# A change to a kernel

A Trainium2 kernel in raw Bass. Each change is traced through the code before it is run; then its result is given, and at the end why.

## The inputs

From the reference program:

~~~python
D_MODEL = 1024
BATCH = 1
SEQ = 256
DEPTH = 2
N_HEADS = 8
N_KV_HEADS = 2
HEAD_DIM = 64
ATTN_WIDTH = N_HEADS * HEAD_DIM
KV_WIDTH = N_KV_HEADS * HEAD_DIM
WINDOW = 128
BLOCK = 128
ROPE_DIM = HEAD_DIM // 4
ROPE_THETA = 500000.0
CONV_WIDTH = D_MODEL - ATTN_WIDTH
CONV_K = 3
MIX_WIDTH = ATTN_WIDTH + CONV_WIDTH
IN_WIDTH = ATTN_WIDTH + 2 * KV_WIDTH + 3 * CONV_WIDTH
SPLITS = (ATTN_WIDTH, ATTN_WIDTH + KV_WIDTH, ATTN_WIDTH + 2 * KV_WIDTH,
          ATTN_WIDTH + 2 * KV_WIDTH + CONV_WIDTH, ATTN_WIDTH + 2 * KV_WIDTH + 2 * CONV_WIDTH)
N_EXPERT_GROUPS = 4
EXPERTS_PER_GROUP = 8
N_EXPERTS = N_EXPERT_GROUPS * EXPERTS_PER_GROUP
TOP_K = 2
D_EXPERT = 512
MOE_BLOCK = 256
EPS = 1e-6
NEG_INF = -1e30
N_MIXERS = 2
D_FF = 2816
POOL_WINDOWS = (2, 4, 8, 16)
N_POOL_GROUPS = 4
POOL_GROUP = D_MODEL // N_POOL_GROUPS
N_HEADS_2 = 16
HEAD_DIM_2 = D_MODEL // N_HEADS_2
N_KV_GROUPS = 4
HEADS_PER_GROUP = N_HEADS_2 // N_KV_GROUPS
ROPE_DIM_2 = HEAD_DIM_2 // 4
def setup_inputs(seed=0):
    out = dict(first_inputs(seed))
    for name, value in second_inputs(seed + 1).items():
        if name != "x":
            out[name + "_2"] = value
    return out
def setup_inputs(seed=0):
    import zlib
    import numpy as np
    out = dict(_drawn_inputs(seed))
    spreads = {}
    factors = {'attn_sink': 8.0,
     'norm_conv_out': 2.841,
     'b_router_group': 18.464,
     'b_router_expert': 14.942,
     'nsa_cmp_pos_k_2': 7.785,
     'norm_attn_out': 3.454,
     'norm_ffn': 3.694}
    for name, (base, spread) in spreads.items():
        noise = np.random.default_rng([zlib.crc32(name.encode()), seed]).standard_normal(out[name].shape)
        drawn = base * np.exp(spread * noise) if base else spread * noise
        out[name] = __import__('jax').numpy.asarray(drawn.astype(out[name].dtype))
    for name, factor in factors.items():
        out[name] = (out[name] * factor).astype(out[name].dtype)
    return out
~~~

## The kernel

This version passes the check below. Parts that the changes do not touch are left out, as marked.

~~~python
from contextlib import ExitStack
import numpy as np
import concourse.bass as bass
from concourse import mybir
F32 = mybir.dt.float32
F32R = mybir.dt.float32r
I32 = mybir.dt.int32
ALU = mybir.AluOpType
ACT = mybir.ActivationFunctionType
AX_X = mybir.AxisListType.X
P = 128
SEQ, D = 256, 1024
TT = SEQ // P
KT = D // P
EPS = 1e-6
DH = 64
SCALE = DH ** -0.5
BIG = 1e30
NE, NG = 32, 4
DE = 512
CAP = 64
PAIRS = NE // 2
MORE = SEQ // CAP - 1
FAR = 1e4
FF = 2816
NCMP = 15
ROPE = 16
THETA = 500000.0
# ... lines 29 to 38 stand in the diff
_at = 0
for _n, _w in (("ident", P), ("upper", P), ("ones", P), ("fold", CAP), ("iota", CAP), ("tie", NG + NE), ("rope_c", TT * ROPE),
# ... lines 41 to 44 left out
def constants():
    c = np.zeros((P, N_CONSTS), np.float32)
    def put(name, a):
        lo, hi = CONSTS[name]
# ... lines 49 to 81 left out
class Follow:
    def __init__(self, step=None):
        self.step, self.n, self.p, self.per = step, {}, None, {}
    def past(self, sem, k=1):
        self.n[sem.name] = (sem, self.n.get(sem.name, (sem, 0))[1] + k)
    def to(self, sem, k=1):
        self.past(sem, k)
        v = self.n[sem.name][1]
        if self.p is not None:
            v = self.p * self.per[sem.name] + (v - self.per[sem.name] * self.first)
        return v
    def after(self, sem, k):
        return self.n.get(sem.name, (sem, 0))[1] + k
    def enter(self, p, per, first=0):
        self.p, self.per, self.first = p, {s.name: k for s, k in per.items()}, first
        self.was = {k: v for k, v in self.n.items()}
    def leave(self, passes):
        got = {k: v[1] - self.was.get(k, (0, 0))[1] for k, v in self.n.items()}
        got = {k: v for k, v in got.items() if v}
        want = {k: v for k, v in self.per.items() if v}
        assert got == want, (got, want)
        for k, v in got.items():
            self.n[k] = (self.n[k][0], self.n[k][1] + v * (passes - 1))
        self.p = None
def build(nc, a, out, stages):
    ctx = ExitStack()
    with ctx:
        def sb(name, shape, dt=F32):
            return ctx.enter_context(nc.sbuf_tensor(name, shape, dt))
        def sem(name):
            return ctx.enter_context(nc.semaphore(name))
        PS = ctx.enter_context(nc.psum_tensor("PS", [P, 8, 512], F32))
        ring = sb("ring", [P, RING, 4096])
        x = sb("x", [P, TT, D])
        hp = sb("hp", [P, TT, D])
# ... lines 117 to 122 stand in the diff
        split = nc.alloc_sbuf_tensor_at("split", [P, SPLIT, 2, HALF], F32R, offset=work_at)
        S_COLS = SPLIT * 2 * HALF
        hid = nc.alloc_sbuf_tensor_at("hid", [P, 4, 2 * CAP], F32R, offset=work_at + 4 * S_COLS)
        H_COLS = 4 * 2 * CAP
        hT_high = nc.alloc_sbuf_tensor_at("hT_high", [P, KT, SEQ], F32R, offset=hT_at)
        hT_low = nc.alloc_sbuf_tensor_at("hT_low", [P, KT, SEQ], F32R, offset=work_at + 4 * S_COLS)
        ffn_hid = nc.alloc_sbuf_tensor_at("ffn_hid", [P, 2, 2, SEQ], F32R,
                                          offset=work_at + 4 * (S_COLS + KT * SEQ))
        xs = nc.alloc_sbuf_tensor_at("xs", [P, 2, KT, 2 * CAP], F32R, offset=hT_at)
        gT = sb("gT", [P, 9, KT])
        cw = sb("cw", [P, 2, 3, 4])
        gaT = sb("gaT", [P, 2, 4])
        gcT = sb("gcT", [P, 2, 4])
# ... lines 136 to 150 stand in the diff
        ident, upper, ones = const("ident"), const("upper"), const("ones")
        ss, root, rstd = small[:, 0:2], small[:, 2:4], small[:, 4:6]
# ... lines 153 to 166 left out
        S = Fields()
        S.set_up = sem("set_up")
        S.const_loaded = sem("const_loaded")
        S.x_loaded = sem("x_loaded")
        S.mix_param_loaded = sem("mix_param_loaded")
        S.param_loaded = sem("param_loaded")
        S.means_loaded = sem("means_loaded")
        S.x_stored = sem("x_stored")
        S.dve_step = sem("dve_step")
        S.act_step = sem("act_step")
        S.x_ready = sem("x_ready")
        S.root_ready = sem("root_ready")
        S.h_ready = sem("h_ready")
        S.hT_psum = sem("hT_psum")
        S.hT_even = sem("hT_even")
        S.hT_odd = sem("hT_odd")
        S.projected = sem("projected")
        S.act_took = sem("act_took")
        S.dve_took = sem("dve_took")
        S.turned_q = sem("turned_q")
        S.q_turned_act = sem("q_turned_act")
        S.q_turned_dve = sem("q_turned_dve")
        S.scored = sem("scored")
        S.masked = sem("masked")
        S.maxed = sem("maxed")
        S.exped = sem("exped")
        S.turned = sem("turned")
        S.turned_taken = sem("turned_taken")
        S.valued = sem("valued")
        S.o_taken = sem("o_taken")
        S.conv_gain = sem("conv_gain")
        S.conv_ss = sem("conv_ss")
        S.conv_root = sem("conv_root")
        S.ya_root = sem("ya_root")
        S.ya_psum = sem("ya_psum")
        S.yaT_ready = sem("yaT_ready")
        S.half_done = sem("half_done")
        S.acc_done = sem("acc_done")
        S.routed = sem("routed")
        S.gate_e = sem("gate_e")
        S.gate_exp = sem("gate_exp")
        S.marked = sem("marked")
        S.ranked = sem("ranked")
        S.flag_ready = sem("flag_ready")
        S.moe_added = sem("moe_added")
        S.ffn_high = sem("ffn_high")
        S.ffn_low = sem("ffn_low")
        S.ffn_used = sem("ffn_used")
        S.ffn_silu = sem("ffn_silu")
        S.ffn_step = sem("ffn_step")
        S.ffn_h = sem("ffn_h")
        S.hT_low = sem("hT_low")
        S.scaled = sem("scaled")
        S.z_built = sem("z_built")
        S.z_pos = sem("z_pos")
        S.hidden = sem("hidden")
        S.hc_ready = sem("hc_ready")
        S.compressed = sem("compressed")
        S.kc_ready = sem("kc_ready")
        S.cscored = sem("cscored")
        S.csub = sem("csub")
        S.cexp = sem("cexp")
        S.p_ready = sem("p_ready")
        S.p_turned = sem("p_turned")
        S.pT_ready = sem("pT_ready")
        S.cvalued = sem("cvalued")
        S.o_first = sem("o_first")
        S.gB_loaded = [sem(f"gB_loaded{i}") for i in range(2)]
        S.loaded = [sem(f"ring_loaded{i}") for i in range(RING)]
        def expert_sems(tag, loaded=None):
# ... lines 237 to 242 stand in the diff
            s.x_made = sem(f"x_made_{tag}")
            s.gu_taken = sem(f"gu_taken_{tag}")
# ... lines 245 to 251 stand in the diff
            s.onehot = sem(f"onehot_{tag}")
            s.onehot_g = sem(f"onehot_g_{tag}")
            s.step = sem(f"step_{tag}")
            s.loaded = loaded or [sem(f"ring_loaded{i}_{tag}") for i in range(RING)]
            return s
        M = expert_sems("moe", S.loaded)
        OV = {l: expert_sems(f"more{l}") for l in range(2) if f"moe{l}" in stages}
# ... lines 259 to 277 left out
        MB = mixer_views()
        def moe_views():
            c = Carve(S_COLS + H_COLS)
            b = Fields()
# ... lines 282 to 289 stand in the diff
            b.posv = c(TT, MORE * NE + 2)
            b.gatev = c(TT, MORE * NE + 2)
# ... lines 292 to 295 left out
            b.oh1, b.oh2, b.mk = c(TT, NE), c(TT, NE), c(TT, NE)
# ... lines 297 to 302 stand in the diff
            b.sF = c(2, SEQ)
            return b
# ... lines 305 to 310 stand in the diff
            b.qnT, b.qrT = c(8, SEQ), c(8, SEQ)
# ... lines 312 to 334 left out
        def z_view(s, g, r, h):
            src = PS[DH * (g % 2):DH * (g % 2 + 1), s, (g // 2) * SEQ:(g // 2 + 1) * SEQ]
            src = src.rearrange("p (n j r) -> p r j n", j=8, r=2)[:, r, :, h:h + NCMP]
# ... lines 338 to 353 left out
        def half_of(first, b, kind):
# ... lines 355 to 358 left out
            src = ring[:, r, 0:KT * width].rearrange("p (k n) -> p k n", k=KT)
            return src[:, :, (b % 2) * BLOCK:(b % 2 + 1) * BLOCK], r
# ... lines 361 to 381 stand in the diff
            def wide(src, lo, hi, used, k):
                load(cols(0, KT, hi - lo), src[:, lo:hi].rearrange("(p k) n -> p k n", k=KT), used, k)
# ... lines 384 to 386 left out
            def expert_src(l, e, which):
                if which == "down":
                    return a["w_expert_down"][l, e].rearrange("(f p) n -> p f n", p=P)
                return a["w_expert_" + which][l, e].rearrange("(p k) n -> p k n", k=KT)
            PAIR = (("gate", 0), ("up", 0), ("gate", 1), ("down", 0), ("up", 1), ("down", 1))
            def pair_loads(l, s, e0, wait, ff):
                for j, (which, e) in enumerate(PAIR):
# ... lines 394 to 430 stand in the diff
            def ffn_loads(i, j):
# ... lines 432 to 448 left out
            sp.dma_start(x[:, :, :], a["x"][0].rearrange("(t p) d -> p t d", p=P)).then_inc(S.x_loaded, 16)
# ... lines 450 to 466 left out
        gains = []
        def gain_list():
            g2 = a["norm_gains_2"]
            src = {"moe0": [a["norm_ffn"][0]], "moe1": [a["norm_ffn"][1]], "final": [a["norm_final"]],
# ... lines 471 to 473 left out
        gains = gain_list()
        N_PARAMS = [0, 0]
        @block.gpsimd
        def _(pool):
            w = Follow()
            def par(dst, src, first=False):
                pool.dma_start(dst, src).then_inc(S.mix_param_loaded if first else S.param_loaded, 16)
                N_PARAMS[0 if first else 1] += 16
            with nc.allow_non_contiguous_dma(reason="small parameters, transposed"):
# ... lines 483 to 491 left out
                for l in range(2):
# ... lines 493 to 495 left out
                    par(rbias[:, l, NG:], a["b_router_expert"][l].partition_broadcast(P))
                mixer_params(1)
# ... lines 498 to 504 stand in the diff
                for s, name in enumerate(("nsa_cmp_pos_k_2", "nsa_cmp_pos_v_2")):
# ... lines 506 to 512 stand in the diff
                if i + 1 < len(gains) and st < stages.index("pool") <= gains[i + 1][0] if "pool" in stages else False:
# ... lines 514 to 520 stand in the diff
            n = [0]
# ... lines 522 to 603 left out
            def mixer(l):
# ... lines 605 to 628 left out
                for part in range(2):
# ... lines 630 to 638 left out
                    src = MB.yaT if part else MB.yc
                    wv = view(slot(), 4, D)
                    for t in range(TT):
                        for h in range(2):
                            for c in range(4):
                                last = pe.matmul(PS[:, 4 * part + 2 * t + h, :], src[:, c, t * P:(t + 1) * P],
                                                 wv[:, c, h * 512:(h + 1) * 512], start=(c == 0), stop=(c == 3))
# ... lines 646 to 654 stand in the diff
                            last = pe.matmul(PS[:, 4 + b, (k % 4) * P:(k % 4 + 1) * P],
                                             hp[:, t, k * P:(k + 1) * P], EB.OH[:, t, :],
                                             start=(t == 0), stop=(t == 1))
                    last.then_inc(s.gathered, 1)
# ... lines 659 to 664 stand in the diff
                                last = pe.matmul(PS[:, 4 + m, :], xs[:, e, 4 * h + k, :], wv[:, k, :],
# ... lines 666 to 668 left out
                def turn_sums():
                    for m in range(2):
                        for ft in range(4):
                            lo = (4 * m + ft) * CAP
                            last = pe.matmul(PS[:, 6, lo:lo + CAP], EB.gu[:, m, ft * P:(ft + 1) * P], const("fold"),
                                             start=True, stop=True)
                    last.then_inc(s.gu_turned, 1)
# ... lines 676 to 681 stand in the diff
                                for c in range(2):
                                    last = pe.matmul(PS[:, 6 + c, :], hid[:, 2 * h + k, :],
                                                     wv[:, k, c * 512:(c + 1) * 512],
                                                     start=(h == 0 and k == 0 and part == 0),
# ... lines 686 to 708 stand in the diff
                        for t in range(TT):
# ... lines 710 to 712 left out
                    pe.wait_ge(s.gu_taken, f.to(s.gu_taken, 2))
                    turn_sums()
                    wide_sums(1, 0, 4)
                    pe.wait_ge(s.g_taken, f.to(s.g_taken))
                    pe.wait_ge(s.h_made, f.to(s.h_made))
                    down(6)
                    wide_sums(1, 1, 8)
                    combine(0)
                    pe.wait_ge(s.gu_taken, f.to(s.gu_taken, 2))
# ... lines 722 to 732 stand in the diff
                for t in range(TT):
                    for k in range(KT):
                        last = pe.matmul(PS[:, 4, t * 64:t * 64 + NG + NE], hT[:, k, t * P:(t + 1) * P],
                                         wr[:, l, k, :], start=(k == 0), stop=(k == KT - 1))
                last.then_inc(S.routed, 1)
                pe.wait_ge(S.marked, w.to(S.marked))
                pe.matmul(PS[:, 5, 0:NE], upper, EB.mk[:, 0, :], start=True, stop=True)
                pe.matmul(PS[:, 5, NE:2 * NE], ones, EB.mk[:, 0, :], start=True, stop=False)
                pe.matmul(PS[:, 5, NE:2 * NE], upper, EB.mk[:, 1, :], start=False, stop=True)
# ... lines 742 to 756 stand in the diff
                    bank = 4 + 2 * (b % 2) + (kind == "up")
# ... lines 758 to 767 left out
                def down(b):
                    pe.wait_ge(S.ffn_low, w.to(S.ffn_low))
                    pe.wait_ge(S.ffn_h, w.to(S.ffn_h))
                    for ft in range(2):
                        for t in range(TT):
                            for hpart, part in ((0, 0), (0, 1), (1, 0)):
                                wv = split[:, buffer_of(b, "down"), part, :].rearrange("p (k n) -> p k n", k=2)
                                for c in range(2):
                                    last = pe.matmul(PS[:, 2 * t + c, :], ffn_hid[:, hpart, ft, t * P:(t + 1) * P],
                                                     wv[:, ft, c * 512:(c + 1) * 512], start=False, stop=False,
                                                     skip_group_check=True)
# ... lines 779 to 795 left out
                for k in range(LOADS["ffn"]):
# ... lines 797 to 803 stand in the diff
                            pe.wait_ge(S.h_ready, w.to(S.h_ready))
# ... lines 805 to 915 left out
        def _(act):
# ... lines 917 to 919 left out
            def copy(o, i):
                return act.activation(o, i, ACT.Copy)
# ... lines 922 to 972 left out
            def mixer(l):
# ... lines 974 to 993 left out
                copy(MB.kT[:, 0, :], PS[:, 7, 0:SEQ]).then_inc(S.q_turned_act, 1)
# ... lines 995 to 1008 left out
                for c in range(4):
                    if c % 2 == 0:
                        act.wait_ge(S.ya_psum, w.to(S.ya_psum))
# ... lines 1012 to 1018 stand in the diff
                        act.wait_ge(s.loaded[r], f.to(s.loaded[r], 16))
                    copy(split[:, u % SPLIT, 0, :], ring[:, r, (u % 2) * HALF:(u % 2 + 1) * HALF]) \
                        .then_inc(s.high_made, 1)
                def high_x(b):
                    act.wait_ge(s.gathered, f.to(s.gathered))
                    copy(xs[:, :, 4 * b:4 * b + 4, 0:CAP].rearrange("p e k s -> p k e s"),
                         PS[:, 4 + b, :].rearrange("p (k e s) -> p k e s", k=4, e=2)).then_inc(s.x_high, 1)
                def silu():
                    act.wait_ge(s.gu_turned, f.to(s.gu_turned))
                    act.activation(EB.sE.rearrange("p a b -> p (a b)"), PS[:, 6, 0:4 * CAP], ACT.Silu) \
# ... lines 1029 to 1044 stand in the diff
                    take_up()
                    high(6)
                    silu()
                    act.wait_ge(s.half_used, f.to(s.half_used))
                    high(7)
                    act.wait_ge(s.half_used, f.to(s.half_used))
                    high(8)
                    take_gate()
# ... lines 1053 to 1059 stand in the diff
                    act.wait_ge(s.half_used, f.to(s.half_used))
                    take_up()
                    if more:
# ... lines 1063 to 1074 stand in the diff
                    high(u)
                high_x(0)
                high_x(1)
                per = {s.half_used: UNITS, s.gathered: 2, s.gu_turned: 2}
# ... lines 1079 to 1084 left out
            def moe(l):
                norm()
                take_hT(None)
                act.wait_ge(S.gate_e, w.to(S.gate_e))
# ... lines 1089 to 1099 stand in the diff
                counted[0] = first_slot(name)
            def ffn(name):
                norm()
                take_hT(FFN_GAIN[name], hT_high)
                def high(b, kind):
                    src, r = half_of(first_slot(name), b, kind)
# ... lines 1106 to 1220 left out
        def _(v):
# ... lines 1222 to 1322 left out
            def mixer(l):
# ... lines 1324 to 1362 left out
                def finish(i, u, o, fac):
                    v.tensor_tensor(MB.ya[:, u.t, u.g * 256:(u.g + 1) * 256].rearrange("p (r d) -> p r d", r=4),
                                    o, fac.unsqueeze(2).to_broadcast([P, 4, DH]), ALU.mult).then_inc(S.o_taken, 1)
# ... lines 1366 to 1368 left out
                for root_sem, o, i, bank in ((S.conv_root, rstdc, rootc, 0), (S.ya_root, rstd, root, 4)):
# ... lines 1370 to 1372 left out
                    for t in range(TT):
# ... lines 1374 to 1380 stand in the diff
                    for t in range(TT):
                        last = v.tensor_tensor(EB.OH[:, t, :].rearrange("p (e s) -> p e s", e=2), iota,
                                               pos[:, t, bass.ds(e, 2)].unsqueeze(2).to_broadcast([P, 2, CAP]),
                                               ALU.is_equal)
                    last.then_inc(s.onehot, 1)
                    v.wait_ge(s.onehot, f.to(s.onehot))
# ... lines 1387 to 1394 stand in the diff
                    v.tensor_tensor(at[:, :, :, CAP:], PS[:, 4 + b, :].rearrange("p (k e s) -> p k e s", k=4, e=2),
                                    at[:, :, :, 0:CAP], ALU.subtract).then_inc(s.x_made, 1)
                def hidden():
                    v.wait_ge(s.silu_done, f.to(s.silu_done))
                    v.tensor_tensor(EB.sE, PS[:, 6, 4 * CAP:].rearrange("p (k s) -> p k s", k=4), EB.sE, ALU.mult) \
                        .then_inc(s.step, 1)
                    v.wait_ge(s.step, f.to(s.step))
                    v.tensor_copy(hid[:, :, 0:CAP], EB.sE).then_inc(s.step, 1)
                    v.wait_ge(s.step, f.to(s.step))
                    v.tensor_tensor(hid[:, :, CAP:], EB.sE, hid[:, :, 0:CAP], ALU.subtract).then_inc(s.h_made, 1)
                def one_pair(e, more):
                    low(3)
                    for t in range(TT):
                        for part in range(2):
                            last = v.tensor_tensor(EB.OHg[:, t, :, part * CAP:(part + 1) * CAP],
                                                   EB.OH[:, t, :].rearrange("p (e s) -> p e s", e=2),
                                                   gate[:, t, bass.ds(e, 2)].unsqueeze(2).to_broadcast([P, 2, CAP]),
                                                   ALU.mult)
                    last.then_inc(s.onehot_g, 1)
# ... lines 1414 to 1433 stand in the diff
                low(0)
                low(1)
                low(2)
                low_x(0)
# ... lines 1438 to 1444 stand in the diff
                v.wait_ge(s.combined, f.to(s.combined, passes))
# ... lines 1446 to 1448 left out
            def first_best(vals, n, key, best, hot, tie, top):
                v.tensor_reduce(top, vals, AX_X, ALU.max).then_inc(S.dve_step, 1)
# ... lines 1451 to 1453 left out
                v.tensor_tensor(key, key, tie.unsqueeze(1).to_broadcast([P, TT, n]), ALU.mult).then_inc(S.dve_step, 1)
                v.wait_ge(S.dve_step, w.to(S.dve_step))
                v.tensor_reduce(best, key, AX_X, ALU.max).then_inc(S.dve_step, 1)
# ... lines 1457 to 1459 left out
            def moe(l):
                norm(gain=gain_rows())
                take_hT(None)
                B = EB
                tie = const("tie")
                gm, gs, pg, m1, d, e2, m2, g1, g2, best = (B.s[:, i, :] for i in (0, 1, 2, 3, 4, 5, 6, 7, 8, 9))
                def over(ap, n):
# ... lines 1467 to 1497 left out
                v.tensor_tensor(g1, g2, pg, ALU.mult).then_inc(S.dve_step, 1)
                v.wait_ge(S.dve_step, w.to(S.dve_step))
                v.tensor_tensor(g2, g1, e2, ALU.mult).then_inc(S.dve_step, 1)
                v.wait_ge(S.dve_step, w.to(S.dve_step))
                v.memset(B.gate[:, :, NE:NE + 2], 0.0).then_inc(S.dve_step, 1)
                v.wait_ge(S.dve_step, w.to(S.dve_step))
                v.memset(B.pos[:, :, NE:NE + 2], FAR).then_inc(S.dve_step, 1)
                v.wait_ge(S.dve_step, w.to(S.dve_step))
                v.tensor_tensor(B.oh1, B.oh1, over(g1, NE), ALU.mult).then_inc(S.dve_step, 1)
                v.wait_ge(S.dve_step, w.to(S.dve_step))
                v.tensor_tensor(B.oh2, B.oh2, over(g2, NE), ALU.mult).then_inc(S.dve_step, 1)
                v.wait_ge(S.dve_step, w.to(S.dve_step))
                v.tensor_tensor(B.gate[:, :, 0:NE], B.oh1, B.oh2, ALU.add).then_inc(S.dve_step, 1)
                v.wait_ge(S.dve_step, w.to(S.dve_step))
                v.tensor_scalar(B.key, B.mk, -FAR, FAR, ALU.mult, ALU.add).then_inc(S.dve_step, 1)
                v.wait_ge(S.dve_step, w.to(S.dve_step))
                v.wait_ge(S.ranked, w.to(S.ranked))
                v.tensor_tensor(B.pos[:, :, 0:NE], PS[:, 5, 0:2 * NE].rearrange("p (t n) -> p t n", t=TT),
                                B.key, ALU.add).then_inc(S.dve_step, 1)
# ... lines 1517 to 1528 stand in the diff
                    v.wait_ge(f.step, f.to(f.step))
                    v.memset(B.posv[:, :, MORE * NE:], FAR).then_inc(f.step, 1)
                    v.wait_ge(f.step, f.to(f.step))
                    for r in range(MORE):
                        v.tensor_copy(B.gatev[:, :, r * NE:(r + 1) * NE], B.gate[:, :, 0:NE]).then_inc(f.step, 1)
                        v.wait_ge(f.step, f.to(f.step))
# ... lines 1535 to 1541 stand in the diff
            def ffn(name):
# ... lines 1543 to 1545 left out
                v.wait_ge(S.hT_odd, w.after(S.hT_odd, 0))
                v.wait_ge(S.hT_even, w.after(S.hT_odd, 0))
# ... lines 1548 to 1551 left out
                def low(b, kind):
                    src, _ = half_of(first_slot(name), b, kind)
                    v.wait_ge(S.ffn_high, w.to(S.ffn_high))
                    at = split[:, buffer_of(b, kind), :, :].rearrange("p a (k n) -> p a k n", k=KT)
                    v.tensor_tensor(at[:, 1], src, at[:, 0], ALU.subtract).then_inc(S.ffn_low, 1)
# ... lines 1557 to 1737 left out
~~~

## The check

Each version is built for the chip and then run in the instruction-level simulator with its race detector on. The run must end, and the outputs must be finite and agree with the reference within bounds. A version can fail by a data race, a semaphore race, a deadlock, NaN or inf, wrong values, a read of memory that it has not written, or a refusal by the build. The simulator fills memory that was never written with NaN and refuses most reads of bytes that still belong to an earlier tile.

## Change 1, to the kernel above

~~~diff
--- before.py
+++ after.py
@@ -29,10 +29,11 @@
 RING = 6
 HALF = 2048
 SPLIT = 3
+LOW_V = 1280
 UNITS = 2 * RING
 BLOCK = 256
 BLOCKS = FF // BLOCK
-WORK = 15904
+WORK = 16928
 STAGES = ["mix0", "moe0", "mix1", "moe1", "final", "ffn00", "pool", "ffn01", "ffn10", "nsa", "ffn11"]
 LOADS = {"mix": 7, "moe": RING * PAIRS, "fin": 0, "ffn": 18, "poo": 1, "nsa": 10}
 CONSTS = {}
@@ -117,6 +118,7 @@
         hT = sb("hT", [P, KT, SEQ])
         hT_at = nc.sbuf_base - 4 * KT * SEQ
         gB = sb("gB", [P, 2, D])
+        gB_at = nc.sbuf_base - 4 * 2 * D
         cst = sb("cst", [P, N_CONSTS])
         work = sb("work", [P, WORK])
         work_at = nc.sbuf_base - 4 * WORK
@@ -136,15 +138,14 @@
         wr = sb("wr", [P, 2, KT, NG + NE])
         rbias = sb("rbias", [P, 2, NG + NE])
         sink = sb("sink", [P, 2, 8])
-        rows1 = sb("rows1", [33, D])
-        pbias, zeros = rows1[0:1, :], rows1[32:33, 0:512]
+        zeros = sb("zeros", [1, P])[:, :]
         w2k = sb("w2k", [P, 2, 2 * DH])
         w2v = sb("w2v", [P, 2, DH])
         cpos = sb("cpos", [P, 2, 16])
         small = sb("small", [P, 64])
         epsb = sb("epsb", [P, 1])
         flag_f = sb("flag_f", [P, 1])
-        flag = sb("flag", [P, 1], I32)
+        flag = sb("flag", [P, 2], I32)
         def const(name, parts=P):
             lo, hi = CONSTS[name]
             return cst[0:parts, lo:hi]
@@ -237,6 +238,7 @@
             s = Fields()
             s.high_made = sem(f"high_made_{tag}")
             s.low_made = sem(f"low_made_{tag}")
+            s.low_rest = sem(f"low_rest_{tag}")
             s.half_used = sem(f"half_used_{tag}")
             s.gathered = sem(f"gathered_{tag}")
             s.x_high = sem(f"x_high_{tag}")
@@ -245,7 +247,8 @@
             s.gu_turned = sem(f"gu_turned_{tag}")
             s.silu_done = sem(f"silu_done_{tag}")
             s.h_made = sem(f"h_made_{tag}")
-            s.y_taken = sem(f"y_taken_{tag}")
+            s.y_high = sem(f"y_high_{tag}")
+            s.y_made = sem(f"y_made_{tag}")
             s.oh_turned = sem(f"oh_turned_{tag}")
             s.g_taken = sem(f"g_taken_{tag}")
             s.combined = sem(f"combined_{tag}")
@@ -282,8 +285,10 @@
             top = c.at
             b.gu = c(2, DE)
             b.sE = c(4, CAP)
-            b.G = c(2, SEQ)
+            b.gs = c(8)
             b.OH = c(TT, P)
+            c.at += 2 * SEQ
+            c.at += D
             b.OHg = c(TT, 2, P)
             b.pos = c(TT, NE + 2)
             b.gate = c(TT, NE + 2)
@@ -297,6 +302,10 @@
             b.s = c(12, TT)
             return b
         EB = moe_views()
+        marks_at = work_at + 4 * (S_COLS + H_COLS + 2 * DE + 4 * CAP + 8 + TT * P)
+        marks = nc.alloc_sbuf_tensor_at("marks", [P, 2, SEQ], F32R, offset=marks_at)
+        y_high = [nc.alloc_sbuf_tensor_at(f"y_high{l}", [P, 2, 512], F32R, offset=gB_at + 4 * D * l) for l in range(2)]
+        y_low = nc.alloc_sbuf_tensor_at("y_low", [P, 2, 512], F32R, offset=marks_at + 4 * 2 * SEQ)
         def ffn_views():
             c = Carve(S_COLS + KT * SEQ + 2 * 2 * SEQ)
             b = Fields()
@@ -305,6 +314,7 @@
         FB = ffn_views()
         pool_means = work[:, 0:2048].rearrange("p (a b c) -> p a b c", a=TT, b=4)
         pool_f = work[:, 2048:4096].rearrange("p (a b) -> p a b", a=TT)
+        pbias = work[0:1, 4096:4096 + D]
         def nsa_views():
             c = Carve()
             b = Fields()
@@ -361,21 +371,24 @@
         FFN_GAIN = {"ffn00": 2, "ffn01": 3, "ffn10": 4, "ffn11": 6}
         def first_slot(stage):
             return sum(LOADS[name[:3]] for name in stages[:stages.index(stage)])
+        MIX_PARAMS, PARAMS = 16 * 7, 16 * (8 + 6 + 6 + 1 + 2 + 1 + 4)
         block = ctx.enter_context(nc.Block())
         @block.sync
         def _(sp):
             w = Follow()
             free = []
             n = [0]
-            def load(dst, src, used, k, passed=None):
+            def load(dst, src, used, k, passed=None, rest=None):
                 r = n[0] % RING
                 if n[0] >= RING:
-                    s, m, over = free[n[0] - RING]
+                    s, m, over, also = free[n[0] - RING]
+                    if also:
+                        sp.wait_ge(also, w.to(also, m))
                     if over:
                         w.past(over)
                     sp.wait_ge(s, w.to(s, m))
                 sp.dma_start(dst(r), src).then_inc(S.loaded[r], 16)
-                free.append((used, k, passed))
+                free.append((used, k, passed, rest))
                 n[0] += 1
             def cols(r_, k, width):
                 return lambda r: ring[:, r, 0:k * width].rearrange("p (k n) -> p k n", k=k)
@@ -394,37 +407,42 @@
                     r = (n[0] + j) % RING
                     if wait:
                         sp.wait_ge(s.low_made, ff.to(s.low_made, 2))
+                        sp.wait_ge(s.low_rest, ff.to(s.low_rest, 2))
                     k = 4 if which == "down" else KT
                     dst = ring[:, r, :].rearrange("p (k n) -> p k n", k=k)
                     sp.dma_start(dst, expert_src(l, e0 + e, which)).then_inc(s.loaded[r], 16)
             def moe_loads(l):
                 for which, e in PAIR:
                     load(cols(0, 4 if which == "down" else KT, D if which == "down" else DE),
-                         expert_src(l, e, which), M.low_made, 2)
-                per = {M.low_made: UNITS}
+                         expert_src(l, e, which), M.low_made, 2, rest=M.low_rest)
+                per = {M.low_made: UNITS, M.low_rest: UNITS}
                 with sp.Fori(1, PAIRS) as p:
                     w.enter(p, per, first=1)
                     pair_loads(l, M, 2 * p, True, w)
                     w.leave(PAIRS - 1)
                 for which, e in PAIR:
-                    free.append((M.low_made, 2, None))
+                    free.append((M.low_made, 2, None, M.low_rest))
                 n[0] += RING
             def more_loads(l):
                 s = OV[l]
                 sp.wait_ge(S.flag_ready, w.to(S.flag_ready))
-                most = sp.value_load(flag[0:1, 0:1], min_val=0, max_val=SEQ)
+                most = sp.value_load(flag[0:1, l:l + 1], min_val=0, max_val=SEQ)
                 with sp.If(most > CAP):
                     sp.wait_ge(M.low_made, w.after(M.low_made, UNITS))
+                    sp.wait_ge(M.low_rest, w.after(M.low_rest, UNITS))
                     v = Follow()
                     pair_loads(l, s, 0, False, v)
                     with sp.Fori(1, MORE * PAIRS) as q:
-                        v.enter(q, {s.low_made: UNITS}, first=1)
+                        v.enter(q, {s.low_made: UNITS, s.low_rest: UNITS}, first=1)
                         pair_loads(l, s, (q % PAIRS) * 2, True, v)
                         v.leave(MORE * PAIRS - 1)
                     sp.wait_ge(s.low_made, v.to(s.low_made, UNITS))
+                    sp.wait_ge(s.low_rest, v.to(s.low_rest, UNITS))
             def mixer_loads(l):
                 wi = a["w_in"][l]
                 for lo, hi, k in ((0, 512, 2), (512, 768, 1), (1280, 1792, 2), (1792, 2304, 2), (768, 1280, 2)):
+                    if n[0] == 2:
+                        sp.wait_ge(S.mix_param_loaded, MIX_PARAMS)
                     wide(wi, lo, hi, S.projected, k)
                 rows(a["w_out"][l], 512, 1024, S.acc_done, 1)
                 rows(a["w_out"][l], 0, 512, S.acc_done, 1)
@@ -498,7 +516,6 @@
                 for n, src in enumerate((a["norm_mix"][1], g2[0, 0], g2[0, 4], g2[1, 0], g2[1, 2], g2[1, 4])):
                     par(gT[:, n + 1, :], src.rearrange("(p k) -> p k", k=KT))
                 par(gT[:, 7, :], g2[0, 2].rearrange("(k p) -> p k", p=P))
-                par(pbias[:, :], a["pool_b_2"].rearrange("o g e -> o (g e)"))
                 for h in range(2):
                     par(w2k[:, :, h * DH:(h + 1) * DH], a["nsa_cmp_wk2_2"][0].rearrange("(c p) d -> p c d", p=P))
                 par(w2v[:, :, :], a["nsa_cmp_wv2_2"][0].rearrange("(c p) d -> p c d", p=P))
@@ -506,7 +523,27 @@
                     for r in range(2):
                         par(cpos[r * DH:(r + 1) * DH, s, :],
                             a[name][0].rearrange("(j r) d -> r d j", r=2)[r])
+            def experts(s, f, first, passes):
+                with pool.Fori(0, passes) as p:
+                    f.enter(p, {s.high_made: UNITS})
+                    for u in range(UNITS):
+                        lo = (u % 2) * HALF
+                        pool.wait_ge(s.high_made, f.to(s.high_made))
+                        pool.tensor_tensor(split[:, u % SPLIT, 1, LOW_V:],
+                                           ring[:, (first + u // 2) % RING, lo + LOW_V:lo + HALF],
+                                           split[:, u % SPLIT, 0, LOW_V:], ALU.subtract).then_inc(s.low_rest, 1)
+                    f.leave(passes)
+            def moe(l):
+                first = first_slot(f"moe{l}")
+                experts(M, w, first, PAIRS)
+                pool.wait_ge(S.flag_ready, w.to(S.flag_ready))
+                most = pool.value_load(flag[0:1, l:l + 1], min_val=0, max_val=SEQ)
+                with pool.If(most > CAP):
+                    experts(OV[l], Follow(), first, MORE * PAIRS)
+            layers = [l for l in range(2) if f"moe{l}" in stages]
             for i, (st, src) in enumerate(gains):
+                while layers and i >= 2 and gains[i - 2][0] >= stages.index(f"moe{layers[0]}"):
+                    moe(layers.pop(0))
                 if i >= 2:
                     pool.wait_ge(S.x_ready, gains[i - 2][0] + 1)
                 pool.dma_start(gB[:, i % 2, :], src.partition_broadcast(P)).then_inc(S.gB_loaded[i % 2], 16)
@@ -514,7 +551,10 @@
                     pool.wait_ge(S.x_ready, stages.index("pool"))
                     pool.dma_start(pool_means, a["means"].rearrange("(t p) w q -> p t w q", p=P)) \
                         .then_inc(S.means_loaded, 16)
-        MIX_PARAMS, PARAMS = N_PARAMS
+                    pool.dma_start(pbias, a["pool_b_2"].rearrange("o g e -> o (g e)")).then_inc(S.means_loaded, 16)
+            while layers:
+                moe(layers.pop(0))
+        assert N_PARAMS == [MIX_PARAMS, PARAMS], N_PARAMS
         @block.tensor
         def _(pe):
             w = Follow()
@@ -646,9 +686,9 @@
                     last.then_inc(S.acc_done, 1)
             def clear_acc():
                 for b in range(4):
-                    pe.matmul(PS[:, b, :], zeros[:, 0:P], zeros[:, :], start=True, stop=False,
+                    pe.matmul(PS[:, b, :], zeros, cst[0:1, 0:512], start=True, stop=False,
                               skip_group_check=True)
-            def experts(s, f, passes, y):
+            def experts(s, f, passes, y_high):
                 def gather(b):
                     for k in range(4 * b, 4 * b + 4):
                         for t in range(TT):
@@ -659,6 +699,7 @@
                 def wide_sums(e, m, u):
                     for h in range(2):
                         pe.wait_ge(s.low_made, f.to(s.low_made))
+                        pe.wait_ge(s.low_rest, f.to(s.low_rest))
                         for k in range(4):
                             for part in range(2):
                                 wv = split[:, (u + h) % SPLIT, part, :].rearrange("p (k n) -> p k n", k=4)
@@ -676,6 +717,7 @@
                 def down(u):
                     for h in range(2):
                         pe.wait_ge(s.low_made, f.to(s.low_made))
+                        pe.wait_ge(s.low_rest, f.to(s.low_rest))
                         for k in range(2):
                             for part in range(2):
                                 wv = split[:, (u + h) % SPLIT, part, :].rearrange("p (k n) -> p k n", k=2)
@@ -686,23 +728,24 @@
                                                      stop=(h == 1 and k == 1 and part == 1))
                         last.then_inc(s.half_used, 1)
                 def combine(e):
-                    pe.wait_ge(s.y_taken, f.to(s.y_taken))
+                    pe.wait_ge(s.y_made, f.to(s.y_made))
                     for t in range(TT):
                         for c in range(2):
-                            last = pe.matmul(PS[:, 2 * t + c, :], EB.G[:, e, t * P:(t + 1) * P],
-                                             y[:, c * 512:(c + 1) * 512], start=False, stop=False,
-                                             skip_group_check=True)
+                            for y in (y_high, y_low):
+                                last = pe.matmul(PS[:, 2 * t + c, :], marks[:, e, t * P:(t + 1) * P], y[:, c, :],
+                                                 start=False, stop=False, skip_group_check=True)
                     return last
                 clear_acc()
                 pe.wait_ge(s.onehot, f.to(s.onehot))
                 gather(0)
                 gather(1)
-                per = {s.onehot: 1, s.x_made: 2, s.low_made: UNITS, s.onehot_g: 1, s.g_taken: 1, s.gu_taken: 4,
-                       s.h_made: 2, s.y_taken: 2}
-                with pe.Fori(0, passes) as p:
-                    f.enter(p, per)
+                per = {s.onehot: 1, s.x_made: 2, s.low_made: UNITS, s.low_rest: UNITS, s.onehot_g: 1, s.g_taken: 1, s.gu_taken: 4,
+                       s.h_made: 2, s.y_made: 2}
+                def one_pair(behind):
                     pe.wait_ge(s.x_made, f.to(s.x_made, 2))
                     wide_sums(0, 0, 0)
+                    if behind:
+                        combine(1).then_inc(s.combined, 1)
                     wide_sums(0, 1, 2)
                     pe.wait_ge(s.onehot_g, f.to(s.onehot_g))
                     for e in range(2):
@@ -722,11 +765,15 @@
                     turn_sums()
                     pe.wait_ge(s.onehot, f.to(s.onehot))
                     gather(0)
+                    gather(1)
                     pe.wait_ge(s.h_made, f.to(s.h_made))
                     down(10)
-                    gather(1)
-                    combine(1).then_inc(s.combined, 1)
-                    f.leave(passes)
+                one_pair(False)
+                with pe.Fori(1, passes) as p:
+                    f.enter(p, per, first=1)
+                    one_pair(True)
+                    f.leave(passes - 1)
+                combine(1).then_inc(s.combined, 1)
                 f.past(s.x_made, 2)
             def moe(l):
                 transpose_h()
@@ -742,15 +789,15 @@
                 pe.matmul(PS[:, 5, 2 * NE:3 * NE], ones, EB.mk[:, 0, :], start=True, stop=False)
                 pe.matmul(PS[:, 5, 2 * NE:3 * NE], ones, EB.mk[:, 1, :], start=False, stop=True) \
                     .then_inc(S.ranked, 1)
-                experts(M, w, PAIRS, gB[:, l, :])
+                experts(M, w, PAIRS, y_high[l])
                 n[0] += RING * PAIRS
                 for r in range(RING):
                     w.past(S.loaded[r], 16 * PAIRS)
                 pe.wait_ge(S.flag_ready, w.to(S.flag_ready))
                 pe.wait_ge(S.moe_added, w.to(S.moe_added))
-                most = pe.value_load(flag[0:1, 0:1], min_val=0, max_val=SEQ)
+                most = pe.value_load(flag[0:1, l:l + 1], min_val=0, max_val=SEQ)
                 with pe.If(most > CAP):
-                    experts(OV[l], Follow(), MORE * PAIRS, gB[:, l, :])
+                    experts(OV[l], Follow(), MORE * PAIRS, y_high[l])
             def ffn():
                 transpose_h()
                 def wide_sums(b, kind):
@@ -797,7 +844,7 @@
                     w.past(S.loaded[n[0] % RING], 16)
                     n[0] += 1
             def pool_mix():
-                pe.wait_ge(S.means_loaded, w.to(S.means_loaded, 16))
+                pe.wait_ge(S.means_loaded, w.to(S.means_loaded, 32))
                 for c in range(KT):
                     for t in range(TT):
                         if c == 0:
@@ -1012,7 +1059,7 @@
                     act.activation(MB.yaT[:, c, :], PS[:, 4 + c // 2, (c % 2) * SEQ:(c % 2 + 1) * SEQ], ACT.Copy,
                                    scale=gaT[:, l, c:c + 1]).then_inc(S.yaT_ready, 1)
                 w.past(S.acc_done, 2)
-            def experts(s, f, first, passes, y):
+            def experts(s, f, first, passes, y_high):
                 def high(u):
                     r = (first + u // 2) % RING
                     if u % 2 == 0:
@@ -1029,16 +1076,19 @@
                         .then_inc(s.silu_done, 1)
                 def take_gate():
                     copy(EB.gu[:, 0, :], PS[:, 4, :]).then_inc(s.gu_taken, 1)
+                def take_gate_scaled():
+                    act.activation(EB.gu[:, 0, :], PS[:, 4, :], ACT.Copy, scale=ones[:, 0:1]).then_inc(s.gu_taken, 1)
                 def take_up():
                     copy(EB.gu[:, 1, :], PS[:, 5, :]).then_inc(s.gu_taken, 1)
-                def take_y():
-                    copy(y.rearrange("p (c n) -> p c n", c=2), PS[:, 6:8, :]).then_inc(s.y_taken, 1)
+                def high_y(e):
+                    act.activation(y_high[:, :, :], PS[:, 6:8, :], ACT.Copy, scale=EB.gs[:, e:e + 1]) \
+                        .then_inc(s.y_high, 1)
                 def one_pair(more):
                     act.wait_ge(s.half_used, f.to(s.half_used))
                     high(3)
                     act.wait_ge(s.half_used, f.to(s.half_used))
                     high(4)
-                    take_gate()
+                    take_gate_scaled()
                     act.wait_ge(s.half_used, f.to(s.half_used))
                     high(5)
                     act.wait_ge(s.half_used, f.to(s.half_used))
@@ -1053,7 +1103,7 @@
                     act.wait_ge(s.half_used, f.to(s.half_used))
                     high(9)
                     act.wait_ge(s.half_used, f.to(s.half_used))
-                    take_y()
+                    high_y(0)
                     high(10)
                     act.wait_ge(s.half_used, f.to(s.half_used))
                     high(11)
@@ -1063,12 +1113,12 @@
                         high(12)
                     silu()
                     high_x(0)
+                    high_x(1)
                     act.wait_ge(s.half_used, f.to(s.half_used))
                     if more:
                         high(13)
                     act.wait_ge(s.half_used, f.to(s.half_used))
-                    take_y()
-                    high_x(1)
+                    high_y(1)
                     if more:
                         high(14)
                 for u in range(SPLIT):
@@ -1089,11 +1139,11 @@
                 act.activation(EB.ge, EB.gd, ACT.Exp).then_inc(S.gate_exp, 1)
                 act.wait_ge(S.gate_e, w.to(S.gate_e))
                 act.activation(EB.s[:, 5, :], EB.s[:, 4, :], ACT.Exp).then_inc(S.gate_exp, 1)
-                experts(M, w, first_slot(f"moe{l}"), PAIRS, gB[:, l, :])
+                experts(M, w, first_slot(f"moe{l}"), PAIRS, y_high[l])
                 act.wait_ge(S.flag_ready, w.to(S.flag_ready))
-                most = act.value_load(flag[0:1, 0:1], min_val=0, max_val=SEQ)
+                most = act.value_load(flag[0:1, l:l + 1], min_val=0, max_val=SEQ)
                 with act.If(most > CAP):
-                    experts(OV[l], Follow(), first_slot(f"moe{l}"), MORE * PAIRS, gB[:, l, :])
+                    experts(OV[l], Follow(), first_slot(f"moe{l}"), MORE * PAIRS, y_high[l])
             def count_loads(name):
                 for k in range(counted[0], first_slot(name)):
                     w.past(S.loaded[k % RING], 16)
@@ -1374,7 +1424,7 @@
                         v.scalar_tensor_tensor(x[:, t, :], psum_rows(bank)(t), o[:, t:t + 1], x[:, t, :],
                                                ALU.mult, ALU.add).then_inc(S.x_ready if bank and t else S.dve_step, 1)
                         v.wait_ge(S.x_ready if bank and t else S.dve_step, w.to(S.x_ready if bank and t else S.dve_step))
-            def experts(s, f, first, passes, pos, gate):
+            def experts(s, f, first, passes, pos, gate, y_high):
                 f.step = s.step
                 iota = const("iota").unsqueeze(1).to_broadcast([P, 2, CAP])
                 def tokens_of(e):
@@ -1387,8 +1437,12 @@
                 def low(u):
                     r = (first + u // 2) % RING
                     v.wait_ge(s.high_made, f.to(s.high_made))
-                    v.tensor_tensor(split[:, u % SPLIT, 1, :], ring[:, r, (u % 2) * HALF:(u % 2 + 1) * HALF],
-                                    split[:, u % SPLIT, 0, :], ALU.subtract).then_inc(s.low_made, 1)
+                    v.tensor_tensor(split[:, u % SPLIT, 1, 0:LOW_V], ring[:, r, (u % 2) * HALF:(u % 2) * HALF + LOW_V],
+                                    split[:, u % SPLIT, 0, 0:LOW_V], ALU.subtract).then_inc(s.low_made, 1)
+                def low_y(e):
+                    v.wait_ge(s.y_high, f.to(s.y_high))
+                    v.scalar_tensor_tensor(y_low[:, :, :], PS[:, 6:8, :], EB.gs[:, e:e + 1], y_high[:, :, :],
+                                           ALU.mult, ALU.subtract).then_inc(s.y_made, 1)
                 def low_x(b):
                     v.wait_ge(s.x_high, f.to(s.x_high))
                     at = xs[:, :, 4 * b:4 * b + 4, :].rearrange("p e k s -> p k e s")
@@ -1414,20 +1468,26 @@
                     low(4)
                     low(5)
                     v.wait_ge(s.oh_turned, f.to(s.oh_turned))
-                    v.tensor_copy(EB.G.rearrange("p a b -> p (a b)"), PS[:, 7, :]).then_inc(s.g_taken, 1)
+                    v.tensor_reduce(EB.gs[:, 0:2], PS[:, 7, :].rearrange("p (e q) -> p e q", e=2), AX_X, ALU.max)
+                    v.tensor_scalar(marks.rearrange("p a b -> p (a b)"), PS[:, 7, :], 0.0, None, ALU.is_gt) \
+                        .then_inc(s.g_taken, 1)
                     low(6)
                     hidden()
                     low(7)
                     tokens_of(e + 2)
-                    for u in (8, 9, 10, 11):
-                        low(u)
+                    low(8)
+                    low(9)
+                    low_y(0)
+                    low(10)
+                    low(11)
                     if more:
                         low(12)
                     hidden()
                     low_x(0)
+                    low_x(1)
                     if more:
                         low(13)
-                    low_x(1)
+                    low_y(1)
                     if more:
                         low(14)
                 tokens_of(0)
@@ -1438,7 +1498,7 @@
                 low_x(1)
                 with v.Fori(0, passes - 1) as p:
                     f.enter(p, {s.high_made: UNITS, s.onehot: 1, s.x_high: 2, s.oh_turned: 1, s.silu_done: 2,
-                                s.step: 4})
+                                s.step: 4, s.y_high: 2})
                     one_pair(2 * p, True)
                     f.leave(passes - 1)
                 one_pair(2 * (passes - 1), False)
@@ -1517,12 +1577,12 @@
                 v.wait_ge(S.dve_step, w.to(S.dve_step))
                 v.tensor_reduce(flag_f[:, :], PS[:, 5, 2 * NE:3 * NE], AX_X, ALU.max).then_inc(S.dve_step, 1)
                 v.wait_ge(S.dve_step, w.to(S.dve_step))
-                v.tensor_copy(flag[:, :], flag_f[:, :]).then_inc(S.flag_ready, 1)
+                v.tensor_copy(flag[:, l:l + 1], flag_f[:, :]).then_inc(S.flag_ready, 1)
                 v.wait_ge(S.flag_ready, w.to(S.flag_ready))
-                experts(M, w, first_slot(f"moe{l}"), PAIRS, B.pos, B.gate).then_inc(S.moe_added, 1)
+                experts(M, w, first_slot(f"moe{l}"), PAIRS, B.pos, B.gate, y_high[l]).then_inc(S.moe_added, 1)
                 v.wait_ge(S.moe_added, w.to(S.moe_added))
                 w.step = S.dve_step
-                most = v.value_load(flag[0:1, 0:1], min_val=0, max_val=SEQ)
+                most = v.value_load(flag[0:1, l:l + 1], min_val=0, max_val=SEQ)
                 with v.If(most > CAP):
                     f = Follow(OV[l].step)
                     v.memset(B.gatev[:, :, MORE * NE:], 0.0).then_inc(f.step, 1)
@@ -1535,7 +1595,7 @@
                         v.tensor_scalar(B.posv[:, :, r * NE:(r + 1) * NE], B.pos[:, :, 0:NE],
                                         float(CAP * (r + 1)), None, ALU.subtract).then_inc(f.step, 1)
                         v.wait_ge(f.step, f.to(f.step))
-                    experts(OV[l], f, first_slot(f"moe{l}"), MORE * PAIRS, B.posv, B.gatev).then_inc(f.step, 1)
+                    experts(OV[l], f, first_slot(f"moe{l}"), MORE * PAIRS, B.posv, B.gatev, y_high[l]).then_inc(f.step, 1)
                     v.wait_ge(f.step, f.to(f.step))
                 v.tensor_copy(flag_f[:, :], rstd[:, 0:1]).then_inc(S.x_ready, 1)
                 v.wait_ge(S.x_ready, w.to(S.x_ready))
~~~

### Trace

1. Hunks in order.
- Constants: LOW_V = 1280, WORK 15904 to 16928.
- Buffers: gB_at added; rows1 removed; zeros [1,P]; flag gets two columns.
- Semaphores: low_rest, y_high and y_made replace y_taken.
- moe views: G removed; gs, marks and y_low placed in work; y_high[l] laid over gB[:, l]; pbias moved into work.
- sync: loads also wait on low_rest; MIX_PARAMS wait at n[0] == 2; PARAMS written as constants.
- gpsimd: new expert loop for columns 1280..2047 of each low half; pbias DMA counted on means_loaded.
- PE: clear_acc operands, low_rest waits, combine with two parts, first pair peeled, gather(1) earlier, combine(1) later.
- ACT: high_y, take_gate_scaled, high_x(1) earlier.
- DVE: low cut to 1280 columns, gs and marks, low_y, low_x(1) earlier.

2. Layout of work. S_COLS = 3·2·2048 = 12288 and H_COLS = 512, so the carve starts at 12800. gu ends at 13824, sE 14080, gs 14088, OH 14344, marks 14856, y_low 15880, OHg 16392, pos 16460, gate 16528, posv 16724, gatev 16920, within 16928. `marks_at` sums to 12800+1024+256+8+256 = 14344 and y_low starts at 14856, so both fall in the two `c.at +=` gaps. Net SBUF growth is +4096 −4096 +512 +4 bytes. N_CONSTS is in left-out lines, so no total can be formed; growth is small.

3. `clear_acc`: lhsT [1,128], rhs `cst[0:1, 0:512]`. ident, upper, ones, fold and iota make exactly 512 columns. They are finite, so 0·c = 0. Both operands start at partition 0. The memset of zeros is in a left-out line; the name is kept.

4. Ring release. Does sync overwrite a slot that gpsimd still reads? pair_loads waits low_made and low_rest by 2 per slot. With first=1 at p=1 the value is 12+(base+2)−12 = base+2; at p=15 slot 5 gives base+180. The last six `free` entries carry M.low_rest, reaching base+192. more_loads waits both totals before its first load, and 48·12 = 576 at its end. Closed.

5. The gpsimd loop. It waits high_made once per unit, 12 per trip, and ACT makes 3+12·15+9 = 192 = 16·12. ACT waited for the slot's load before its copy, so high_made carries that order. It reads lo+1280..lo+2048, 768 columns, and writes 768 in SBUF; DVE writes 0..1279. PE waits both semaphores: six calls of two units make 12. Reuse of a split buffer at u+3: ACT waits half_used(u), PE incremented that after low_rest(u), and gpsimd follows ACT. No PSUM operand is involved, which the Trainium skill's PSUM page forbids on that engine.

6. Could the gpsimd queue block itself? It runs moe(0) at i = 2 since gains[0] is stage 1, and moe(1) at i = 3 since gains[1] is stage 3. The gain DMA at i = 2 waits x_ready 2, which needs moe0 finished; it follows moe(0). The danger is the wait `x_ready, stages.index("pool")` = 6: if it fired at i = 2, moe(1) would never start. It fires where st < 6 <= next gain's stage. At i = 2 st is 4 (final, one row), so the question is whether gains[3] is stage 5. That list is in left-out lines. The printed gT rows take g2[0,0], [0,2] and [0,4], leaving [0,1] as a natural ffn00 row at stage 5, which would put the wait at i = 3, behind moe(1). Nothing printed shows a fault here, but it stays the residual doubt.

7. Flag columns. gpsimd reads flag[0, l] late, possibly while DVE is in the next stage. The layer 1 value goes to column 1, so the late read of column 0 is not overwritten. Closed by `flag[:, l:l + 1]`.

8. PE counts after peeling. y_made: one wait in pair 0, two in each of 15 trips, one at the end, 32 in all; DVE makes 2·16. At p = 1, combine(1) waits 2+(2−2) = 2. x_made: 32 waited plus past 2 equals 2+2·16. onehot: 1+16 on both sides. combined: 15+1 = 16, what DVE waits for.

9. Delayed combine(1) against overwrites. marks of pair p+1 are written after oh_turned, which PE signals after wide_sums(0,0,0), combine(1) and wide_sums(0,1,2). The Trainium skill's TensorE page says MATMULs complete in program order, so the old marks have been read. y_high is rewritten at high_y(0) after the 8th half_used (unit 7, down(6)), later than combine(1). y_low follows y_high. high_y(1) follows the 12th half_used, later than combine(0). Closed.

10. PSUM banks. Bank 7 gets the turned one-hots only after combine(1) waited y_made, hence after both readers of banks 6 and 7. The second turn_sums into bank 6 comes after combine(0)'s y_made wait. ACT reads 6:8, then DVE after y_high, never together. gather(1) into bank 5 moved ahead of down(10): PE has already waited gu_taken 2, so bank 5 is free. Next pair's bank 4 write waits x_made 2, after both low_x. ACT on bank 5 and DVE on bank 4 differ.

11. xs rewrite: high_x(1) needs gathered, which PE signals after wide_sums(1,1,8), the last reader of xs. Safe.

12. Cycle check at the pair's end. PE: turn_sums, gathers, wait h_made, down(10). ACT: high(12), silu, high_x(0), high_x(1), wait 11, high(13), wait 12, high_y(1), high(14). DVE: low(12), hidden, low_x both, low(13), low_y(1), low(14). The gathers need only onehot, issued earlier; h_made needs silu; down(10) needs units 10 and 11, already made. Next pair's first sums need units 12 and 13, both before low_y(1). No cycle. Mid-pair, low(8) and low(9) precede low_y(0), as PE's order needs.

13. gs. tensor_reduce carries no increment; the following tensor_scalar increments g_taken. Is a stale scalar possible, as the Trainium skill's VectorE page warns for adjacent instructions? The next instruction reads PS and not gs. low_y(0) comes after hidden()'s step waits and after y_high; ACT's read follows down(6), which waited g_taken behind both strict-FIFO DVE instructions. The next write of gs follows oh_turned, later than y_made and so than y_high. Closed.

14. Values. Each slot holds at most one token, so the max over 256 tokens is its gate; softmax gates are positive, so is_gt 0 gives its mark. marks·(gs·y) equals the former G·y. y_high + y_low restores gs·y, marks are exact, and unused slots give 0. low_y has one PSUM tensor; all combine operands are F32R. `ones[:, 0:1]` scales by 1.

15. gB overlay: y_high[0] on slot 0 and the final gain DMA waits x_ready 2, after combined. moe1's gain is in slot 1, read by norm before experts. Closed.

16. Parameters: the 28 in PARAMS fit four router loads per layer plus the printed ones, and an assert guards them. sync's wait for 112 depends only on gpsimd's first DMAs. pbias lies at 4096..5119, clear of the means and pool_f, and is loaded after x_ready 6; PE waits 32, so both DMAs have landed.

17. Weighing: no certain fault. The riskiest new access is the late combine(1) reading marks and y_high, closed by oh_turned and half_used being signalled behind it on PE. Residual doubts are the left-out gain list and the zeros memset. The forecast is a pass.

Verdict before the run: it passes the check (chance of passing: 85 in 100).

### Result

The version passed the check.

## Why change 1 passed

A near version failed with a data race:

~~~text
RaceCondition: Single-core race (core 0)
WRITE(flag) without proper synchronization with prior op READ(flag) which is Pool_sequencer instruction #481, but this WRITE is only synchronized with Pool_sequencer instructions through #478.
Prior Instruction I-648 :  PL TensorLoad wait:S[flag_ready]>=1 out=[R[Pool_tmp_load_flag_647]] in=[dt.int32@flag_set:[[1, 1], [1, 1]]] 
Current Instruction I-10279 : DVE TensorCopy wait:S[dve_step]>=154 out=[dt.int32@flag_set:[[1, 128], [1, 1]]] in=[dt.float32@flag_f_set:[[1, 128], [1, 1]]]  update:S[flag_ready]++1
~~~

From that version to this one (the hunks that bear on the fault; 3 others are left out):

~~~diff
--- before.py
+++ after.py
@@ -146,5 +146,5 @@
         epsb = sb("epsb", [P, 1])
         flag_f = sb("flag_f", [P, 1])
-        flag = sb("flag", [P, 1], I32)
+        flag = sb("flag", [P, 2], I32)
         def const(name, parts=P):
             lo, hi = CONSTS[name]
@@ -538,5 +538,5 @@
                 experts(M, w, first, PAIRS)
                 pool.wait_ge(S.flag_ready, w.to(S.flag_ready))
-                most = pool.value_load(flag[0:1, 0:1], min_val=0, max_val=SEQ)
+                most = pool.value_load(flag[0:1, l:l + 1], min_val=0, max_val=SEQ)
                 with pool.If(most > CAP):
                     experts(OV[l], Follow(), first, MORE * PAIRS)
@@ -1578,10 +1578,10 @@
                 v.tensor_reduce(flag_f[:, :], PS[:, 5, 2 * NE:3 * NE], AX_X, ALU.max).then_inc(S.dve_step, 1)
                 v.wait_ge(S.dve_step, w.to(S.dve_step))
-                v.tensor_copy(flag[:, :], flag_f[:, :]).then_inc(S.flag_ready, 1)
+                v.tensor_copy(flag[:, l:l + 1], flag_f[:, :]).then_inc(S.flag_ready, 1)
                 v.wait_ge(S.flag_ready, w.to(S.flag_ready))
                 experts(M, w, first_slot(f"moe{l}"), PAIRS, B.pos, B.gate, y_high[l]).then_inc(S.moe_added, 1)
                 v.wait_ge(S.moe_added, w.to(S.moe_added))
                 w.step = S.dve_step
-                most = v.value_load(flag[0:1, 0:1], min_val=0, max_val=SEQ)
+                most = v.value_load(flag[0:1, l:l + 1], min_val=0, max_val=SEQ)
                 with v.If(most > CAP):
                     f = Follow(OV[l].step)
~~~

The easiest place to break was Pool's new late read of `flag`. DVE increments `flag_ready` before `experts` runs, while Pool reads only after its own `experts(M, w, first, PAIRS)`. The last thing PE, and through `combined` DVE, needs from Pool in the main run is the final `low_rest`. When the overflow branch is not taken, Pool posts nothing after its `value_load` that DVE must await before the layer 1 write. `flag_ready` orders write before read, but not that read before the next write.

The near version had one column. Its message names exactly this pair: Pool's TensorLoad I-648, sequencer #481, against DVE's TensorCopy I-10279, ordered only through #478. The deciding rule comes from the message and the code: an overwrite must be ordered behind every earlier reader.

Here `flag = sb("flag", [P, 2], I32)`, the write to `flag[:, l:l + 1]` and Pool's read of `flag[0:1, l:l + 1]` make the bytes disjoint. Each column is written once, before its readers run, so no write of a column follows a read of that column.

The earlier passing kernel rewrote one column too, but Pool did not read it. The readers on PE, ACT and sync went on to signal or load work that DVE's next stage needs.

A late Pool read taking layer 1's value could choose the wrong branch. Whether the time between makes that reachable on a chip was not run.

The trace in hindsight. The forecast was right. Step 7 decided it: it saw that Pool "reads flag[0, l] late, possibly while DVE is in the next stage" and closed that on the column index, the very fault of the near version. It did not spell out that the last `low_rest` precedes the load, which is why nothing orders the two. Step 6 rested on the left-out gain list, step 3 on the left-out memset of `zeros`, and step 16 partly on unseen parameter loads. The pass settles, for the simulator, that Pool's `x_ready` wait does not block `moe(1)`, that `zeros` is written, and that the parameter assert holds. Step 17 ranked the late `combine(1)` as riskiest; the run gives no evidence against its closure.

To carry over. When an engine gains a read of a flag that is rewritten per layer, check that something it signals after the read is awaited before the next write, or that each layer has its own bytes; the semaphore announcing the value orders only write before read.
